# A change to a kernel

A Trainium2 kernel in raw Bass. Each change is traced through the code before it is run; then its result is given, and at the end why.

## The inputs

From the reference program:

~~~python
D_MODEL = 1024
BATCH = 1
SEQ = 512
DEPTH = 4
CTX_LEN = 256
GRID_W = 64
N_MIXERS = 3
EPS = 1e-6
GDN_HEAD_DIM = 128
GDN_QK_HEADS = D_MODEL // GDN_HEAD_DIM
GDN_V_HEADS = 2 * GDN_QK_HEADS
GDN_KEY_DIM = GDN_QK_HEADS * GDN_HEAD_DIM
GDN_VAL_DIM = GDN_V_HEADS * GDN_HEAD_DIM
GDN_CONV_DIM = 2 * GDN_KEY_DIM + GDN_VAL_DIM
GDN_IN_DIM = GDN_CONV_DIM + GDN_VAL_DIM + 4 * GDN_V_HEADS
GDN_CONV_WIDTH = 4
GDN_CHUNK = 64
LRU_WIDTH = D_MODEL
LRU_BLOCKS = 8
LRU_BLOCK = LRU_WIDTH // LRU_BLOCKS
LRU_CONV_WIDTH = 4
LRU_C = 8.0
ATT_HEAD_DIM = 64
ATT_Q_HEADS = D_MODEL // ATT_HEAD_DIM
ATT_KV_HEADS = ATT_Q_HEADS // 4
ATT_GROUP = ATT_Q_HEADS // ATT_KV_HEADS
ATT_Q_DIM = ATT_Q_HEADS * ATT_HEAD_DIM
ATT_KV_DIM = ATT_KV_HEADS * ATT_HEAD_DIM
ATT_IN_DIM = 2 * ATT_Q_DIM + 2 * ATT_KV_DIM
ATT_WINDOW = 128
ATT_BLOCK = 128
ROPE_BASE = 10000.0
N_GDN_LAYERS = (DEPTH + 2) // 3
N_LRU_LAYERS = (DEPTH + 1) // 3
N_ATT_LAYERS = DEPTH // 3
~~~

The reference program's inputs, by name, type and shape:

~~~text
x: float32 [1, 512, 1024]
c: float32 [1, 1024]
ctx: float32 [1, 256, 1024]
c_ctx: float32 [1024]
ada_w: float32 [4, 1024, 3072]
ada_b: float32 [4, 3072]
norm_pre: float32 [4, 1024]
norm_post: float32 [4, 1024]
gdn_w_in: float32 [2, 1024, 6208]
gdn_conv_w: float32 [2, 4, 4096]
gdn_a_log: float32 [2, 2, 16]
gdn_dt_bias: float32 [2, 2, 16]
gdn_g_norm: float32 [2, 128]
gdn_w_out: float32 [2, 2048, 1024]
lru_w_in: float32 [1, 1024, 2048]
lru_conv_w: float32 [1, 4, 1024]
lru_conv_b: float32 [1, 1024]
lru_w_ra: float32 [1, 2, 8, 128, 128]
lru_b_ra: float32 [1, 2, 1024]
lru_w_ri: float32 [1, 2, 8, 128, 128]
lru_b_ri: float32 [1, 2, 1024]
lru_lam: float32 [1, 2, 1024]
lru_w_out: float32 [1, 1024, 1024]
att_w_in: float32 [1, 1024, 2560]
att_sinks: float32 [1, 16]
att_w_out: float32 [1, 1024, 1024]
~~~

## The kernel

This version passes the check below. Parts that the changes do not touch are left out, as marked.

~~~python
from contextlib import ExitStack
import numpy as np
import concourse.bass as bass
from concourse import mybir
F32 = mybir.dt.float32
U32 = mybir.dt.uint32
BF16 = mybir.dt.bfloat16
ACT = mybir.ActivationFunctionType
ALU = mybir.AluOpType
AX = mybir.AxisListType
ds = bass.ds
D = 1024
P = 128
KD = D // P
SEQ, CTX = 512, 256
T = CTX + SEQ
NT = T // P
CT = CTX // P
DEPTH = 4
EPS = 1e-6
PARTS = ((0, CTX), (CTX, T))
GH = 8
# ... lines 23 to 25 left out
AKV, AGRP, AHD, WIN = 4, 4, 64, 128
ROPE_BASE, GRID_W = 10000.0, 64
LNEXP = "natural_log_exp_and_others"
# ... lines 29 to 61 left out
    def __init__(self, env, name, per=1, step=1, loops=1):
# ... lines 63 to 67 left out
        self.sem, self.base = entry
        self.per, self.step, self.n = per, step, 0
        entry[1] += loops * per * step
    def at(self, h, k=None):
        k = self.per if k is None else k
        return h * (self.per * self.step) + (self.base + k * self.step)
# ... lines 74 to 76 left out
def hold(env, eng):
    eng.sem_inc(env.held, 1)
# ... lines 79 to 83 left out
def build(nc, a):
    ctx = ExitStack()
    with ctx:
        env = Env()
        env.raised = []
        env.nc, env.ctx, env.a, env.counted = nc, ctx, a, {}
        env.lead, env.tail_load = {}, {}
        sb = lambda n, s, d=F32: ctx.enter_context(nc.sbuf_tensor(n, s, d))
        env.cst = sb("cst", [P, CST_W])
        env.mask = sb("mask", [P, MASK_W], U32)
        env.vec = sb("vec", [P, 5, P])
        env.mod = sb("mod", [P, DEPTH, 24, 2])
        env.amul = sb("amul", [P, DEPTH, KD, 2])
        env.gmul = sb("gmul", [P, DEPTH, KD, 2])
        env.stat = sb("stat", [P, 8, 16])
        env.epsc = sb("epsc", [P, 4])
        env.identb = sb("identb", [P, P], BF16)
        env.x = sb("x", [P, NT, D])
        env.hT = sb("hT", [P, KD, T])
        env.W = sb("W", [P, 6, KD, P])
        arena_bytes = (nc.sbuf_bytes_remaining() if callable(nc.sbuf_bytes_remaining) else nc.sbuf_bytes_remaining) - 256
        arena_bytes = arena_bytes // 64 * 64
        env.arena_w = arena_bytes // 4
        env.arena = sb("arena", [P, env.arena_w])
        env.ps = ctx.enter_context(nc.psum_tensor("ps", [P, 8, 512], F32))
        env.ident, env.ones, env.upper, env.lower, env.cap_f, env.cap_b, env.perm = (
            env.cst[:, i * P:(i + 1) * P] for i in range(7))
        env.cos, env.sin = (env.cst[:, 7 * P + i * SEQ:7 * P + (i + 1) * SEQ] for i in range(2))
        env.band = env.cst[:, 7 * P + 2 * SEQ:]
        env.m4 = env.mask[:].rearrange("p (two l c) -> p two l c", two=2, l=LEVELS)
        env.held = ctx.enter_context(nc.semaphore("held"))
        env.bar = ctx.enter_context(nc.semaphore("phase_done"))
        phases = [start_phase(env), ada_norm_phase(env)]
        gdn_i = 0
        for l in range(LAYERS_RUN):
# ... lines 119 to 121 left out
            elif l % 3 == 1:
# ... lines 123 to 156 left out
def carve(env, specs):
    o, out = 0, {}
    for name, shape, *count in specs:
        n = int(np.prod(shape))
        views = []
        for _ in range(count[0] if count else 1):
# ... lines 163 to 165 left out
            elif len(shape) == 3:
# ... lines 167 to 172 left out
def flat(ap):
    return ap.rearrange("p a b -> p (a b)")
# ... lines 175 to 179 left out
    env.ada_wsem = [Sig(env, f"ada_w{i}", 1, 16, DEPTH) for i in range(ADA_CHUNKS)]
# ... lines 181 to 237 left out
ADA_ARENA = [("w", (ADA_CHUNKS, KD, 512)), ("cc", (KD, 32)), ("part", (2, 512)), ("sel", (2,)), ("rows", (5, P)), ("junk", (2, D))]
# ... lines 239 to 241 left out
def ada_norm_phase(env):
# ... lines 243 to 259 left out
    def sync(sp):
        with sp.Fori(0, DEPTH - 1) as h:
            for c in range(NCH):
                sp.wait_ge(used.sem, used.at(h, c + 1))
                hold(env, sp)
                ada_load(env, sp, v, wsem, ds(h + 1, 1), c)
        sp.wait_ge(tr.sem, tr.at(0))
    def tensor(pe):
# ... lines 268 to 276 left out
        with pe.Fori(0, DEPTH) as h:
            for c in range(NCH + 1):
# ... lines 279 to 286 left out
                if c >= 1:
# ... lines 288 to 290 left out
                    for m in range(4):
                        mm = pe.matmul(env.ps[:, 2 + i, 2 * m:2 * m + 2], v.part[:, i, m * P:(m + 1) * P], v.sel,
                                       start=True, stop=True)
                    mm.then_inc(summed.sem, 1)
    def scalar(act):
# ... lines 296 to 304 left out
        def layers(lo, hi):
            with act.Fori(lo, hi) as h:
                for c in range(NCH):
                    act.wait_ge(used.sem, used.at(h, c + 1))
                    act.wait_ge(summed.sem, summed.at(h, c + 1 - 2))
                    act.copy(v.part[:, c % 2], env.ps[:, c % 2, :]).then_inc(kept.sem, 1)
# ... lines 311 to 383 left out
class Seq:
    def __init__(self, env, name, keys, step=1, inner=None):
# ... lines 386 to 391 left out
        self.sem, self.base, self.step, self.n = entry[0], entry[1], step, 0
# ... lines 393 to 395 left out
    def at(self, *key):
        if key not in self.place:
            assert key[0] not in self.units, (self.name, key)
            return self.base
        return self.base + self.step * (self.place[key] + 1)
    def up(self, *key):
        assert self.keys[self.n] == key, (self.name, self.keys[self.n], key)
        self.n += 1
# ... lines 404 to 411 stand in the diff
COST = {"0": (1,) * 8, "1": (2,) * 8, "G": (0.52,) * 3, "t": (0.26,) * 3, "k": (0.26,) * 3}
def fill_plan(last):
    plan, done, uses, before, last_in = {}, {}, [], {}, {}
    bank = 6
    for n in range(-2, GU + 1):
        unit, tile = 0 <= n + 1 < GU, n < 2 * GH - 2
        fresh = unit and n >= 0
        short = last and n % 2 == 1
        steps = []
        def add(use, b, lo=0, hi=None):
# ... lines 422 to 429 left out
        wide = ["V0", "V1"] * fresh + ["Z0"] * (fresh and not last)
        order += (["o1"] if last else ["o0", "o1"]) * (0 <= n - 1 < GU)
        order += wide
        if n == -2:
            order = ["X0", "X1", "V0", "V1"] + ["Z0"] * (not last) + ["Z1", "x0", "x1"]
        for use in order:
# ... lines 436 to 438 left out
        at = 0
        for use in normed:
# ... lines 441 to 448 left out
        for i, use in enumerate(small):
# ... lines 450 to 456 left out
        evenly = sum(step[3] for step in steps if step[0][0] != "t") - sum(FILL[:2])
        share = max(evenly / sum(FILL[2:]), 0.5) + 0.001
        spent, goal, at = 0.0, 0.0, 0
        for p in range(POS):
            goal += 99 if p >= POS - 2 else FILL[p] if p < 2 else FILL[p] * share
# ... lines 462 to 473 left out
def gdn_phase(env, l, j):
    a = env.a
    last = l == DEPTH - 1
    LO = CTX if last else 0
    w_in = a["gdn_w_in"][j]
    NEG, KDEC, DCH, COL = range(4)
# ... lines 480 to 491 stand in the diff
    U = range(GU)
    SLOTS = range(-2, GU + 1)
    TILES = range(-2, 2 * GH - 2)
    BOTH = range(2)
    seq = lambda name, keys, step=1: Seq(env, "gdn_" + name, keys, step)
# ... lines 497 to 505 left out
    wx = seq("w_x", [(n,) for n in TILES], 16)
    wv = seq("w_v", [(m,) for m in U], 16)
    wz = seq("w_z", [(m,) for m in U], 16)
    gl = seq("g_row", [(m, d) for m in U for d in BOTH], 16)
    gcap = seq("g_capped", [(m, d) for m in U for d in BOTH])
    garg = seq("g_arg", [(m, d) for m in U for d in BOTH])
    gexp = seq("g_exp", [(m, d) for m in U for d in BOTH])
    eg = seq("eg", [(m, d) for m in U for d in BOTH], 16)
    st = seq("st", [(m,) for m in U], 16)
    ad = Seq(env, "gdn_fill_done", uses, inner=range(GU - 2))
    aev = Seq(env, "gdn_fill_kept", uses, inner=range(GU - 2))
# ... lines 517 to 523 stand in the diff
    inm = seq("inm", [(m, lv, d, k) for m in U for lv in range(LEVELS) for d in BOTH for k in "mt"])
    rf = seq("rf", [(m, k, d) for m in U for k in ("r0", "t1", "t2", "t3") for d in BOTH])
    rev = seq("rev", [(m, i, d) for m in U for i in range(3) for d in BOTH])
    xlo = seq("xlo", [(m, d) for m in U for d in BOTH])
    m1 = seq("m1", [(m, d) for m in U for d in BOTH])
    mtf = seq("mtf", [(m, d) for m in U for d in BOTH])
    qkd = seq("qkd", [(m, d) for m in U for d in BOTH])
    qdd = seq("qdd", [(m, d) for m in U for d in BOTH])
    convx = seq("convx", [(n, i) for n in TILES for i in range(4)])
    convv = seq("convv", [(m, i) for m in U for i in range(4)])
    sx = seq("silu_x", [(n, i) for n in TILES for i in range(1 if last and n % 2 else 0, 2)])
    sv = seq("silu_v", [(m, i) for m in U for i in range(2)])
    sqx = seq("sqx", [(n,) for n in TILES])
    xrs = seq("x_rs", [(n,) for n in TILES])
    nrm = seq("nrm", [(n,) for n in TILES])
    kkn = seq("kkn", [(h,) for h in range(GH)])
# ... lines 540 to 543 left out
    out_at = lambda s: not last or s >= CT
    rve = seq("rve", [(m, s, d, k) for m in U for s in range(NT) for d in BOTH for k in "kv" if (s < NT - 1 if k == "k" else out_at(s))])
    ro = seq("ro", [(m, s, d) for m in U for s in range(NT) for d in BOTH])
# ... lines 547 to 553 left out
    g_tail = [flat(t)[:, i * 256:(i + 1) * 256] for t in v.NAT + v.MF + [v.KK] for i in range(3)]
# ... lines 555 to 565 left out
    def sc_col(kind, c, m, d):
        return v.table[:, (kind * NT + c) * 2 + d, m:m + 1]
# ... lines 568 to 571 left out
    def halves(t):
        return t.rearrange("p (i c) n -> p i (c n)", i=2)
    def cols(c):
        return slice(c * P, (c + 1) * P)
    def padcols(c):
        o = PAD_AT[0] + c * P if c < CT else PAD_AT[1] + (c - CT) * P
# ... lines 578 to 585 stand in the diff
        return -2 if n == -1 else n
    def q_from(n):
        return CTX if last and n % 2 else 0
    first_x = flat(v.OT)[:, 0:D].rearrange("p (k n) -> p k n", k=KD) if l else env.W[:, 0]
    def load_first(sp):
        sp.dma_start(first_x, w_in.rearrange("(k p) n -> p k n", p=P)[:, :, KC_:KC_ + P]).then_inc(*wx.up(-2))
    if l:
        env.lead[l] = (load_first, first_x, wx.sem, wx.at(-2), before[-2, "X1"][0])
# ... lines 594 to 600 left out
    def sync(sp):
        wk = w_in.rearrange("(k p) n -> p k n", p=P)
        def load_x(n):
            h = (n + 2) // 2
            c = (KC_ if n % 2 == 0 else QC) + h * P
            sp.dma_start(env.W[:, 0], wk[:, :, c:c + P]).then_inc(*wx.up(n))
        def load_v(m):
            sp.dma_start(env.W[:, 1], wk[:, :, VC + m * P:VC + (m + 1) * P]).then_inc(*wv.up(m))
        def load_z(m):
# ... lines 610 to 616 stand in the diff
                sp.dma_start(env.W[:, k % 3].rearrange("p a b -> p (a b)"), w_tail[:, k]).then_inc(*tw[k % 3].up(k, "w"))
                sp.dma_start(g_tail[k], a["scratch"][k][:, CTX:CTX + 256]).then_inc(*tw[k % 3].up(k, "g"))
        if l:
            ahead(sp)
        sp.wait_ge(t_set.sem, t_set.at("zero"))
        column = lambda t, d: a[t][j, d:d + 1].rearrange("o n -> n o")
# ... lines 623 to 628 left out
        for d in BOTH:
            sp.dma_start(a["sums"][d], R2[32 * d:32 * d + 16]).then_inc(*t_row.up(d, 0))
            sp.dma_start(a["rows"][d], R5[32 * d:32 * d + 16]).then_inc(*t_row.up(d, 1))
        sp.wait_ge(t_row.sem, t_row.at(1, 1))
        load_g(0)
        for n in SLOTS:
            m = n + 1
            if 0 <= m < GU:
                sp.wait_ge(ro.sem, ro.at(m - 2, NT - 1, 1))
# ... lines 638 to 646 stand in the diff
            if n == GU - 1:
                load_tail(3, 6)
            if n - 1 in U:
                sp.wait_ge(og.sem, og.at(n - 1, 1))
                sp.dma_start(a["scratch"][n - 1][:, LO:T], v.OT[:, (n - 1) % 2, LO:T]).then_inc(*st.up(n - 1))
            if 0 <= m and m + 1 < GU:
# ... lines 653 to 656 left out
            if n == GU - 2:
                sp.wait_ge(st.sem, st.at(n - 1))
                sp.wait_ge(ad.sem, ad.at(n, "Z1"))
                sp.wait_ge(rf.sem, rf.at(m, "t1", 1))
                load_tail(0, 3)
            if n == GU - 1:
                load_tail(6, GU - 2)
                sp.wait_ge(st.sem, st.at(GU - 2))
                load_tail(GU - 2, TAIL_K)
                env.tail_load[l](sp)
        sp.wait_ge(st.sem, st.at(GU - 1))
    def tensor(pe):
        ps = env.ps
        def table(p):
# ... lines 671 to 675 left out
            if p == 5:
                pe.wait_ge(t_dve.sem, t_dve.at("tok1"))
                pe.wait_ge(t_set.sem, t_set.at("hot1"))
                for d in BOTH:
                    mm = pe.matmul(ps[:, 4 + d, 0:NT * 16], hot[:, d], tokT[:, :, 32 * d:32 * d + 16], start=True, stop=True)
# ... lines 681 to 684 left out
        def fill(n, use, i, steps):
            m, part = max(n + 1, 0), int(use[1])
            b, prev = before[n, use]
            t0, t1 = PARTS[part % 2]
            starts = i == 0 or (use == "G0" and q_from(n) and i == CT)
            if starts and prev:
                pe.wait_ge(aev.sem, aev.at(*prev))
            if use[0] in "XVZ":
                slot = "XVZ".index(use[0])
                if i == 0 and (part == 0 or q_from(n) and use[0] == "X" or last and use[0] == "Z"):
# ... lines 695 to 700 left out
            elif use[0] in "ox":
# ... lines 702 to 706 left out
            else:
                c = 3 * part + i
# ... lines 709 to 713 left out
                elif use[0] == "k":
# ... lines 715 to 721 left out
        def forward(lo, hi):
            for k, t, i in tail[lo:hi]:
                if t == 0 and i == 0:
                    pe.wait_ge(tw[k % 3].sem, tw[k % 3].at(k, "g"))
                if k == 0:
                    pe.wait_ge(mtf.sem, mtf.at(GU - 1, t))
# ... lines 728 to 732 left out
        def levels(m, p, sides=BOTH):
# ... lines 734 to 744 left out
            elif p < 15 and p % 2:
                lv = (p - 1) // 2
                s = 1 << lv
                for d in BOTH:
                    pe.wait_ge(inm.sem, inm.at(m, lv - 1, d, "t"))
                    mcol = half_cols(Mb[d], s, d)
# ... lines 751 to 754 left out
            elif p < 15:
# ... lines 756 to 767 left out
            elif p == 15:
                for d in BOTH:
                    pe.wait_ge(inm.sem, inm.at(m, LEVELS - 1, d, "t"))
                    pe.wait_ge(nlo.sem, nlo.at(m, d, "low"))
                    for c in range(NT):
                        for i, part in enumerate((NATb[d][:, c], v.NLOb[d][:, c], NLLb[d][:, c], v.nidb)):
                            pe.matmul(unit(d, c), part, Mb[d][:, c], start=(i == 0), stop=False)
                        mm = pe.matmul(unit(d, c), env.identb[:], env.identb[:], start=False, stop=True)
                    mm.then_inc(*rf.up(m, "r0", d))
            elif p == 16:
                for d in BOTH:
# ... lines 779 to 782 left out
                    mm.then_inc(*rf.up(m, "t1", d))
            elif p == 17:
                for d in BOTH:
                    pe.wait_ge(rev.sem, rev.at(m, 1, d))
                    pe.wait_ge(m1.sem, m1.at(m, d))
                    for c in range(NT):
                        mm = pe.matmul(unit(d, c), Xb[d][:, c], Mb[d][:, c], start=False, stop=True, skip_group_check=True)
                    mm.then_inc(*rf.up(m, "t2", d))
            else:
                for d in sides:
# ... lines 793 to 795 left out
                    mm.then_inc(*rf.up(m, "t3", d))
        def scan(m, p):
            s = p // 3 if p != 1 else 0
            for d in BOTH:
# ... lines 800 to 804 left out
                elif p % 3 == 1:
# ... lines 806 to 811 left out
                    pe.matmul(ps[:, 4 + d, P:2 * P], MT[d][:, c], v.R[:, d] if s else v.vtok[:, c],
                              start=True, stop=True).then_inc(*rv.up(m, s, d))
                else:
# ... lines 815 to 818 left out
                        mm = pe.matmul(ps[:, 4 + d, 2 * P:3 * P], v.ktok[:, c], v.VK[:, d], start=True, stop=True)
                    if not out_at(s):
                        mm.then_inc(*ro.up(m, s, d))
                        continue
                    pe.wait_ge(qkd.sem, qkd.at(m, d))
# ... lines 824 to 830 stand in the diff
                fill(-2, use, i, steps)
        pe.wait_ge(t_pad.sem, t_pad.at("w"))
        project(pe, env, 4, (0, 1)).then_inc(*t_mm.up("rows"))
        for n in SLOTS:
            if n == GU:
                forward(TAIL_LEFT, TAIL_SUM)
            for p in range(POS):
                if n == -2:
                    table(p)
# ... lines 840 to 845 left out
                if n == GU - 1:
# ... lines 847 to 850 left out
    def scalar(act):
        ps = env.ps
        hold(env, act)
        act.preload_act_table_set(LNEXP)
        act.wait_ge(t_ld.sem, t_ld.at("al1"))
        act.activation(alc, alc, ACT.Exp).then_inc(*t_act.up("al"))
        def soft():
            act.wait_ge(t_dve.sem, t_dve.at("abs"))
            act.activation(R1, R1, ACT.Exp, scale=-1.0).then_inc(*t_act.up("e1"))
            act.wait_ge(t_act.sem, t_act.at("e1"))
            act.activation(R1, R1, ACT.Ln, bias=env.epsc[:, 3:4]).then_inc(*t_act.up("l1"))
        def table(p):
            if p == 2:
                act.wait_ge(t_dve.sem, t_dve.at("gcb"))
                act.activation(R5[0:64], R2[0:64], ACT.Exp).then_inc(*t_act.up("eg"))
            if p == 4:
                act.wait_ge(t_dve.sem, t_dve.at("tok1"))
                for d in BOTH:
                    act.activation(tab[:, NEG, :, d], tokT[:, :, 32 * d:32 * d + 16], ACT.Exp).then_inc(*t_act.up(f"neg{d}"))
            if p == 6:
                act.wait_ge(t_dve.sem, t_dve.at("kt1"))
                act.activation(tab[:, KDEC], tab[:, KDEC], ACT.Exp).then_inc(*t_act.up("kdec"))
                for d in BOTH:
                    act.activation(tab[:, DCH, :, d], ps[:, 4 + d, 0:NT * 16].rearrange("p (c n) -> p c n", n=16),
                                   ACT.Exp).then_inc(*t_act.up(f"dch{d}"))
                act.wait_ge(t_act.sem, t_act.at("dch1"))
        def keep(n, use):
            m, part = max(n + 1, 0), int(use[1])
            b = before[n, use][0]
            t0, t1 = PARTS[part % 2]
# ... lines 881 to 887 stand in the diff
            if use[0] == "X":
                act.wait_ge(convx.sem, convx.at(n - 1, 3))
                act.copy(v.pad[:, 0, padded], src).then_inc(*aev.up(n, use))
            elif use[0] == "V":
                act.wait_ge(convv.sem, convv.at(m - 1, 3))
                act.wait_ge(ad.sem, ad.at(n - 1, "t1"))
                act.copy(v.pad[:, 1, padded], src).then_inc(*aev.up(n, use))
# ... lines 895 to 900 stand in the diff
                else:
                    act.wait_ge(qkd.sem, qkd.at(n, 1))
                c = CT if part == 0 and q_from(n) else 0
                act.copy((v.KK if n % 2 == 0 else v.QK)[:, 3 * part + c:3 * part + 3], three[:, c:3]).then_inc(*aev.up(n, use))
            elif use[0] == "k":
                act.wait_ge(ro.sem, ro.at(n, NT - 2, 1))
                act.copy(v.ktok[:, 3 * part:3 * part + 3], three).then_inc(*aev.up(n, use))
            elif use[0] == "t":
                act.wait_ge(rr.sem, rr.at(n, NT - 1, 1))
                act.copy(v.vtok[:, 3 * part:3 * part + 3], three).then_inc(*aev.up(n, use))
            else:
                sc, e = (1.0 / P, 0) if use[0] == "o" else (1.0, 0) if n % 2 == 0 else (float(P), 1)
                act.activation(v.sq[:, t0:t1], src, ACT.Ln, scale=sc, bias=env.epsc[:, e:e + 1]).then_inc(*aev.up(n, use))
                if part == 1:
                    act.wait_ge(aev.sem, aev.at(n, use))
                    done_sig = ors.up(n - 1) if use[0] == "o" else xrs.up(n)
                    lo = LO if use[0] == "o" else q_from(n)
                    act.activation(v.sq[:, lo:T], v.sq[:, lo:T], ACT.Exp, scale=-0.5).then_inc(*done_sig)
        def levels(m, p):
            for d in BOTH:
                if p == 2:
                    act.wait_ge(natd.sem, natd.at(m, d))
                    act.copy(NATb[d], NAT[d]).then_inc(*natb.up(m, d))
                elif p < 15 and p % 2:
# ... lines 925 to 929 left out
                elif p == 15:
                    act.wait_ge(rf.sem, rf.at(m, "r0", d))
                    act.copy(halves(Xb[d]), both_banks(d)).then_inc(*rev.up(m, 0, d))
                elif p == 16:
                    act.wait_ge(rf.sem, rf.at(m, "t1", d))
                    act.copy(halves(Mb[d]), both_banks(d)).then_inc(*rev.up(m, 1, d))
                elif p == 17:
                    act.wait_ge(rf.sem, rf.at(m, "t2", d))
                    act.copy(halves(MTb[d]), both_banks(d)).then_inc(*rev.up(m, 2, d))
# ... lines 939 to 946 stand in the diff
                act.wait_ge(rv.sem, rv.at(m, s, d))
                if s < NT - 1:
                    act.activation(v.VK[:, d], ps[:, 4 + d, P:2 * P], ACT.Copy,
                                   scale=sc_col(KDEC, c, m, d)).then_inc(*rve.up(m, s, d, "k"))
                if out_at(s):
                    act.copy(v.V[:, d], ps[:, 4 + d, P:2 * P]).then_inc(*rve.up(m, s, d, "v"))
        def silu_x(n):
# ... lines 954 to 958 left out
                act.wait_ge(ksd.sem, ksd.at(h - 1))
            else:
                act.wait_ge(qdd.sem, qdd.at(n, 1))
            for i, (t0, t1) in enumerate(PARTS):
                if t0 < q_from(n):
# ... lines 964 to 969 stand in the diff
                act.activation(v.pad[:, 1, PAD_AT[i]:PAD_AT[i] + t1 - t0], v.acc[:, 1, t0 + 2 * i:t1 + 2 * i],
                               ACT.Silu).then_inc(*sv.up(m, i))
        act.wait_ge(t_set.sem, t_set.at("pad"))
        for p in range(2):
            for use in done[-2, p]:
                keep(-2, use)
        soft()
        for n in SLOTS:
            m = n + 1
# ... lines 979 to 991 stand in the diff
                    silu_x(n)
                if p == 14 and m in U:
                    silu_v(m)
                for use in done[n, p] if n > -2 or p >= 2 else []:
                    keep(n, use)
                if p == POS - 1 and m in U:
                    hold(env, act)
                    act.preload_act_table_set(LNEXP)
    def vector(dve):
        ps = env.ps
# ... lines 1002 to 1019 left out
        dve.tensor_copy(hot[:, 0], env.ident[:, P - 1:P].broadcast_to([P, P])).then_inc(*t_set.up("hot0"))
        dve.tensor_copy(hot[:, 1], env.ident[:, 0:1].broadcast_to([P, P])).then_inc(*t_set.up("hot1"))
# ... lines 1022 to 1031 left out
        dve.tensor_tensor(R0, R0, R1, ALU.add).then_inc(*t_dve.up("sp"))
        dve.wait_ge(t_dve.sem, t_dve.at("sp"))
# ... lines 1034 to 1042 left out
        dve.tensor_copy(tokT[:, 0:4], ps[:, 2, :].rearrange("p (c n) -> p c n", n=P)).then_inc(*t_dve.up("tok0"))
        dve.tensor_copy(tokT[:, 4:6], ps[:, 3, 0:2 * P].rearrange("p (c n) -> p c n", n=P)).then_inc(*t_dve.up("tok1"))
        dve.wait_ge(t_dve.sem, t_dve.at("tok1"))
        for d in BOTH:
            dve.tensor_tensor(tab[:, COL, :, d], tokT[:, :, 64 + 32 * d:80 + 32 * d], tokT[:, :, 32 * d:32 * d + 16],
# ... lines 1048 to 1057 left out
        def conv(i, tile, sig, key, lo):
            col = lambda w: convt[:, w, tile:tile + 1]
            acc, pad = v.acc[:, i], v.pad[:, i]
            lo = lo + 2 if lo else 0
            dve.tensor_scalar(acc[:, lo:CONVW], pad[:, lo:CONVW], col(0), None, ALU.mult).then_inc(*sig.up(key, 0))
            for w in range(1, 4):
                dve.wait_ge(sig.sem, sig.at(key, w - 1))
# ... lines 1065 to 1077 stand in the diff
                    wide = lambda t: t.rearrange("p (b s) -> p b s", s=s).unsqueeze(1).broadcast_to([P, NT, 64 // s, s])
                    bank = lambda b: ps[:, b, 0:384].rearrange("p (c b s) -> p c b s", c=NT, s=s)
                    if lv == 0:
                        dve.wait_ge(minit.sem, minit.at(m, d, "t"))
                        dve.wait_ge(inx.sem, inx.at(m, 0, d))
                        src_m, src_t = bank(2 * d), bank(2 * d + 1)
# ... lines 1084 to 1086 left out
                    hold(env, dve)
                    dve.copy_predicated(half_cols(Mb[d], s, d), wide(env.m4[:, d, lv]), src_m).then_inc(*inm.up(m, lv, d, "m"))
                    hold(env, dve)
                    dve.copy_predicated(half_cols(MTb[d], s, 1 - d), wide(env.m4[:, 1 - d, lv]), src_t).then_inc(*inm.up(m, lv, d, "t"))
            elif p == 16:
# ... lines 1092 to 1094 left out
            elif p == 17:
                for d in BOTH:
                    dve.wait_ge(rev.sem, rev.at(m, 1, d))
                    dve.wait_ge(rv.sem, rv.at(m - 1, NT - 1, d))
                    dve.tensor_tensor(halves(MT[d]), halves(MTb[d]), both_banks(d), ALU.add).then_inc(*m1.up(m, d))
            else:
                for d in BOTH:
                    dve.wait_ge(rf.sem, rf.at(m, "t3", d))
                    dve.tensor_tensor(halves(MT[d]), halves(MT[d]), both_banks(d), ALU.add).then_inc(*mtf.up(m, d))
# ... lines 1104 to 1116 stand in the diff
                c = chunk(d, s)
                if p % 3 == 0:
                    dve.wait_ge(rks.sem, rks.at(m, s, d))
                    dve.scalar_tensor_tensor(v.R[:, d], ps[:, 4 + d, 0:P], sc_col(NEG, c, m, d), v.vtok[:, c],
                                             ALU.mult, ALU.add).then_inc(*rr.up(m, s, d))
                else:
                    dve.wait_ge(ro.sem, ro.at(m, s, d))
                    if s == 0:
                        dve.tensor_copy(v.S[:, d], ps[:, 4 + d, 2 * P:3 * P]).then_inc(*rue.up(m, s, d, "s"))
                    elif s < NT - 1:
# ... lines 1127 to 1131 left out
                    if s == LO // P and d == 0:
# ... lines 1133 to 1136 left out
                        dve.tensor_tensor(ot, ot, ps[:, 4 + d, 3 * P:4 * P], ALU.add).then_inc(*rue.up(m, s, d, "o"))
        def finish(m):
            ot = v.OT[:, m % 2, LO:T]
            dve.wait_ge(ors.sem, ors.at(m))
            dve.scalar_tensor_tensor(ot, ot, env.vec[:, 1, GN_ROW + j:GN_ROW + j + 1], v.sq[:, LO:T],
                                     ALU.mult, ALU.mult).then_inc(*og.up(m, 0))
# ... lines 1143 to 1158 stand in the diff
                    dve.wait_ge(aev.sem, aev.at(n, "G1"))
                    dve.tensor_tensor(v.KK, v.KK, v.offneg.unsqueeze(1).broadcast_to([P, NT, P]), ALU.mult).then_inc(*kkn.up(n // 2 + 1))
                if p == 7 and n in TILES:
                    h = (n + 2) // 2
                    dve.wait_ge(aev.sem, aev.at(n, "X1"))
                    dve.wait_ge(sx.sem, sx.at(n - 1, 1))
                    conv(0, h + (8 if n % 2 == 0 else 0), convx, n, q_from(n))
                if p == 9 and n - 1 in U:
                    finish(n - 1)
                if p == 13 and m in U:
                    dve.wait_ge(aev.sem, aev.at(vz(n), "V1"))
                    dve.wait_ge(sv.sem, sv.at(m - 1, 1))
                    conv(1, 16 + m, convv, m, 0)
                if p == 14 and n in TILES:
                    t = v.k if n % 2 == 0 else v.q
# ... lines 1174 to 1179 stand in the diff
        idb = env.ident.unsqueeze(1).broadcast_to([P, NT, P])
# ... lines 1181 to 1196 stand in the diff
                    pool.tensor_tensor(NAT[d], NAT[d], NATb[d], ALU.subtract).then_inc(*nlo.up(m, d, "rest"))
                    pool.wait_ge(nlo.sem, nlo.at(m, d, "rest"))
# ... lines 1199 to 1206 stand in the diff
                pool.wait_ge(og.sem, og.at(n - 1, 0))
                lo = q_from(n)
                pool.tensor_tensor(v.sq[:, lo:T], t[:, lo:T], t[:, lo:T], ALU.mult).then_inc(*sqx.up(n))
            if m in U:
                pool.wait_ge(nrm.sem, nrm.at(n if n % 2 else n - 1))
                pool.wait_ge(eg.sem, eg.at(m, 1))
                for d in BOTH:
                    qd = flat(QD[m % 2][d])[:, LO:T]
                    pool.tensor_tensor(qd, qd, v.q[:, LO:T], ALU.mult).then_inc(*qdd.up(m, d))
# ... lines 1216 to 1219 left out
            if n in U:
# ... lines 1221 to 1223 left out
                ot = v.OT[:, n % 2, LO:T]
                pool.tensor_tensor(v.sq[:, LO:T], ot, ot, ALU.mult).then_inc(*osq.up(n))
    return dict(ahead=ahead, sync=sync, tensor=tensor, scalar=scalar, vector=vector, gpsimd=gpsimd)
def lru_phase(env, l):
# ... lines 1228 to 1234 left out
    env.out_ready = out_ready = [(sig, sig.at("g")) for sig in out_ld]
    w_out = a["lru_w_out"][j].rearrange("(k p) n -> p k n", p=P)
    N = range(LRU_N)
    seq = lambda name, keys, step=1: Seq(env, "lru_" + name, keys, step)
# ... lines 1239 to 1253 left out
    ex = seq("decay", per(*two))
# ... lines 1255 to 1267 left out
    env.lead[l] = (load_first, first_u, wu.sem, wu.at(0), 7)
# ... lines 1269 to 1273 left out
    def sync(sp):
# ... lines 1275 to 1280 left out
        def load_g(n):
            for g in range(4):
                sp.dma_start(v.gw[n % 2][:, g], gw[g % 2][g // 2, n]).then_inc(*wg.up(n, g))
# ... lines 1284 to 1288 left out
        load_g(0)
        for n in N:
            if n + 1 < LRU_N:
# ... lines 1292 to 1296 left out
                load_g(n + 1)
# ... lines 1298 to 1315 left out
        ps = env.ps
# ... lines 1317 to 1349 left out
    def scalar(act):
        ps = env.ps
        act.wait_ge(lamd.sem, lamd.at(0, 4))
        hold(env, act)
        act.preload_act_table_set(LNEXP)
        act.activation(v.lam[:, 1], v.lam[:, 1], ACT.Exp, scale=-1.0).then_inc(lama.sem, 1)
# ... lines 1356 to 1363 left out
        for n in N:
# ... lines 1365 to 1380 left out
            for d in range(2):
                act.activation(v.a[n % 2][:, d], v.r[n % 2][:, d], ACT.Exp, scale=v.lam[:, 6, 8 * d + n:8 * d + n + 1]).then_inc(*ex.up(n, d))
# ... lines 1383 to 1474 left out
def att_plan():
    plan, done, order = {}, {}, []
    for w in range(AKV + 1):
# ... lines 1478 to 1481 left out
        last = {use: max(i for _, u, i, c in steps if u == use) for g, use in uses}
        slots = range(ATT_STEP * (w - 1), ATT_STEP * w) if w < AKV else range(ATT_STEP * (w - 1), ATT_Z_LAST + 1)
        each = sum(step[3] for step in steps) / len(slots)
        spent, goal, at = 0.0, 0.0, 0
        for p in slots:
            for third in range(3):
                goal += each * ATT_THIRDS[third] / sum(ATT_THIRDS)
                here = []
                while at < len(steps) and (spent < goal - 1e-6 or (p == slots[-1] and third == 2)):
                    g, use, i, c = steps[at]
                    here.append((g, use, i, i == last[use]))
# ... lines 1493 to 1498 left out
def att_phase(env, l):
# ... lines 1500 to 1503 left out
    v = carve(env, [(name + "1", shape) for name, shape in both] + [
                    ("rot", (SEQ,)), ("sk", (16,)), ("mx", (2, 4)), ("nm", (2, 4)), ("se", (2, 4)), ("es", (2, 4)),
                    ("sums", (2, 4)), ("rec", (2, 4)), ("s", (4, 640), 2), ("pt", (5, 512), 2), ("bandb", (2, P)),
# ... lines 1507 to 1510 left out
    env.out_ready = out_ready = [(sig, sig.at("g")) for sig in out_ld]
    env.out_ld = out_ld
    w_out = a["att_w_out"][j].rearrange("(k p) n -> p k n", p=P)
    plan, done, order = att_plan()
    seq = lambda name, keys, step=1: Seq(env, "att_" + name, keys, step)
    G = range(AKV)
    TILES = range(AKV * NT)
# ... lines 1518 to 1520 left out
    before = {key: order[i - 2] if i >= 2 else (-1, order[i][1]) for i, key in enumerate(order)}
# ... lines 1522 to 1528 left out
    blocks_of = [(n, i) for n in TILES for i in range(len(blocks(n % NT)))]
# ... lines 1530 to 1545 left out
    sed = seq("sink_arg", [(n,) for n in TILES])
    esd = seq("sink_exp", [(n,) for n in TILES])
    den = seq("den", [(n, k) for n in TILES for k in ("sum", "rec")])
    nrm = seq("prob", [(n, r) for n in TILES for r in range(AGRP)])
    tp = seq("turn", blocks_of)
    te = seq("turned", blocks_of)
    pv = seq("values", [(n,) for n in TILES])
    og = seq("gated", [(n,) for n in TILES])
# ... lines 1554 to 1559 left out
    def turns_at(p, part):
# ... lines 1561 to 1563 left out
        i = part if p % 2 == 0 else 2 + part
        if p % 2 == 0 and part == 2:
# ... lines 1566 to 1572 left out
    first_kv = flat(v.s[0])[:, 0:D].rearrange("p (k n) -> p k n", k=KD)
# ... lines 1574 to 1577 left out
    env.lead[l] = (load_first, first_kv, wkv.sem, wkv.at(0, 1), fill_bank("KV1"))
    def sync(sp):
# ... lines 1580 to 1603 left out
        sp.dma_start(v.sk, flat_dram(a["att_sinks"][j]).partition_broadcast(P)).then_inc(*skl.up("all"))
# ... lines 1605 to 1631 left out
    def tensor(pe):
        ps = env.ps
        pe.wait_ge(cst.sem, cst.at("pdup1"))
        def fill(g, use, i, end):
# ... lines 1636 to 1653 left out
            elif use == "vt":
                mm = pe.transpose(ps[:, b, i * AHD:(i + 1) * AHD], v.kv[AHD:P, i * P:(i + 1) * P], env.ident[AHD:P, AHD:P])
            elif use[0] == "k":
                pe.wait_ge(aev.sem, aev.at(g, "KV1"))
                src = v.kv[0:AHD, lanes(use)]
                mm = pe.matmul(ps[:, b, 0:CTX if use == "kd0" else SEQ], flat(v.pdup if use == "kp" else v.dup)[0:AHD], src,
# ... lines 1660 to 1735 left out
    def scalar(act):
        ps = env.ps
        def keep(g, use):
# ... lines 1739 to 1743 left out
            elif use[0] == "Q":
                act.wait_ge(sc.sem, sc.at(ATT_STEP * (g - 1) - 1, 1))
                act.activation(v.q[g % 2][:, int(use[1]), lanes(use)], src, ACT.Copy, scale=SC).then_inc(*aev.up(g, use))
            elif use == "kd0":
                act.wait_ge(sc.sem, sc.at(ATT_STEP * (g - 1) - 1, 1))
                act.copy(v.k[g % 2][:, 0:CTX], src).then_inc(*aev.up(g, use))
            elif use == "vt":
# ... lines 1751 to 1755 left out
        def exps(p):
# ... lines 1757 to 1759 left out
            for i in range(2):
# ... lines 1761 to 1765 left out
                act.activation(v.s[n % 2][:, r, 0:w], pair_cols(w, i), ACT.Exp, bias=v.nm[:, n % 2, r:r + 1],
                               accum_out=v.sums[:, n % 2, r:r + 1]).then_inc(*ex.up(p, i))
            if pair == 1:
                act.wait_ge(sed.sem, sed.at(n))
                act.activation(v.es[:, n % 2], v.se[:, n % 2], ACT.Exp).then_inc(*esd.up(n))
# ... lines 1771 to 1785 left out
    def vector(dve):
        ps = env.ps
# ... lines 1788 to 1819 left out
        def normalise(n):
            w = len(blocks(n % NT)) * P
            dve.wait_ge(esd.sem, esd.at(n))
            dve.tensor_tensor(v.rec[:, n % 2], v.sums[:, n % 2], v.es[:, n % 2], ALU.add).then_inc(*den.up(n, "sum"))
# ... lines 1824 to 1884 left out
    at = lambda k: env.arena_w // 8 * 8 - (k + 1) * (D + T)
    return (lambda k: env.arena[:, at(k):at(k) + D]), (lambda k: env.arena[:, at(k) + D:at(k) + D + T])
def out_phase(env, l):
# ... lines 1888 to 1891 left out
    last = l == DEPTH - 1
    tiles = list(range(CT, NT)) + ([] if last else list(range(CT)))
# ... lines 1894 to 1898 left out
    order = [(s[0], int(s[1])) for s in (TAIL_ORDER if joint else OUT_ORDER) if int(s[1]) < len(tiles) and not (last and s[0] != "Y")]
    turn = {} if last else TAIL_TURN if joint else OUT_TURN
# ... lines 1901 to 1910 left out
    seq = lambda name, keys, step=1: Seq(env, "out_" + name, keys, step)
# ... lines 1912 to 1917 left out
    env.tail_load[l] = tail_load
# ... lines 1919 to 1928 left out
    xsq = seq("x_square", per(0 if last else 1))
    xvar = seq("x_var", per(0 if last else 1))
    xstd = seq("x_std", per(0 if last else 1))
    xrs = seq("x_rstd", per(0 if last else 1))
    xnd = seq("x_norm", per(0 if last else 1))
    trd = seq("turned", per(0 if last else 1))
    hta = seq("h_act", per(0 if last else 4))
    htd = seq("h_dve", per(0 if last else 4))
    stored = seq("stored", per(1) if last else [], 16)
    def sync(sp):
        g0 = CTX if last else 0
# ... lines 1940 to 1948 left out
        if not last:
            env.lead[l + 1][0](sp)
        if last:
# ... lines 1952 to 1961 left out
    def tensor(pe):
        ps = env.ps
# ... lines 1964 to 1994 left out
        if joint:
            for at, k in enumerate(ks[:KC - 4]):
# ... lines 1997 to 2002 left out
                if at in TAIL_TURN_AT and not last:
# ... lines 2004 to 2024 left out
        if not last:
# ... lines 2026 to 2032 left out
    def scalar(act):
        ps = env.ps
# ... lines 2035 to 2038 left out
        for stage, n in order:
# ... lines 2040 to 2050 left out
            elif stage == "X":
# ... lines 2052 to 2064 left out
    def vector(dve):
        ps = env.ps
# ... lines 2067 to 2073 left out
        for stage, n in order:
# ... lines 2075 to 2092 left out
            elif stage == "X":
# ... lines 2094 to 2109 left out
def kernel(**inputs):
# ... lines 2111 to 2115 left out
    for name in _INS:
        arrays[f"in_{name}"] = np.ascontiguousarray(inputs[name])
        aps[name] = nc.dram_tensor(f"in_{name}", arrays[f"in_{name}"].shape, F32, kind="ExternalInput").ap()
    for name, arr, dt in (("cst", cst, F32), ("mask", mask, U32)):
        arrays[f"in_{name}"] = arr
        aps[name] = nc.dram_tensor(f"in_{name}", arr.shape, dt, kind="ExternalInput").ap()
    aps["rows"] = nc.dram_tensor("decay_rows", (2, 16, T), F32).ap()
    aps["sums"] = nc.dram_tensor("decay_sums", (2, 16, T), F32).ap()
    aps["scratch"] = nc.dram_tensor("gated", (16, P, T), F32).ap()
    aps["out"] = nc.dram_tensor("out_0", (1, SEQ, D), F32, kind="ExternalOutput").ap()
    build(nc, aps)
    return _run(nc, [arrays], core_ids=[0]).results[0]["out_0"]
~~~

## The check

Each version is built for the chip and then run in the instruction-level simulator with its race detector on. The run must end, and the outputs must be finite and agree with the reference within bounds. A version can fail by a data race, a semaphore race, a deadlock, NaN or inf, wrong values, a read of memory that it has not written, or a refusal by the build. The simulator fills memory that was never written with NaN and refuses most reads of bytes that still belong to an earlier tile. The race detector takes semaphore waits and drains, with what follows from them, as order. Queue order serves between TensorE's matmuls and transposes, except in the row-tile case below; on another engine it does not order a compute instruction's write after an earlier compute instruction's read, whatever the distance. It also counts as data races, when nothing orders them, two engines on one PSUM bank and 32-partition quadrant, reads included; two matmuls from different row tiles of one tiling mode into one bank and quadrant; and two Pool instructions in which different Q7 cores both read or both write the same 16 partitions, the cores being counted from each operand's start partition. A wait on an engine's compute instruction covers its earlier compute instructions. Most reads of SBUF or PSUM bytes last written under another tensor's name are refused, padding included.

## Change 1, to the kernel above

~~~diff
--- before.py
+++ after.py
@@ -404,8 +404,9 @@
         return self.sem, self.step
 GU = 2 * GH
 POS = 19
-G_AT = 8
-FILL = (6, 5, 4, 5, 5, 4, 5, 5, 3, 5, 5, 4, 5, 5, 5, 4, 7, 0)
+G_AT = 11
+EXP_AT = 13
+FILL = (5, 5, 4, 5, 5, 4, 5, 5, 3, 5, 5, 4, 5, 5, 5, 4, 7, 0)
 AFTER = {"x": 12, "G": 15, "k": 15, "t": POS - 2}
 FIRST = {"X0": 0, "X1": 1, "V0": 2, "V1": 4, "Z0": 6, "Z1": 8, "x0": 12, "x1": 12, "G0": 16, "G1": 16}
 SPLIT = {2: (8,), 4: (5, 6, 8), 6: (4, 5, 6, 7, 8)}
@@ -480,12 +481,12 @@
     v = carve(env, [("pad", (2, PADW)), ("acc", (2, CONVW)), ("q", (T,)), ("k", (T,)), ("kS", (T,)), ("sq", (T,)),
                     ("vtok", (NT, P)), ("ktok", (NT, P)), ("sz", (2, T)), ("KK", (NT, P)), ("QK", (NT, P)),
                     ("OT", (2, T)), ("S", (2, P)), ("R", (2, P)), ("V", (2, P)), ("VK", (2, P)), ("offneg", (P,)),
-                    ("NAT", (NT, P), 2), ("MF", (NT, P), 2), ("MT", (NT, P), 2), ("QKD", (NT, P), 4),
+                    ("NAT", (NT, P), 2), ("MF", (NT, P), 2), ("MT", (NT, P), 2), ("QKD", (NT, P), 2),
                     ("Xb", (NT, P), 2), ("NATb", (NT, P), 2), ("Mb", (NT, P), 2), ("MTb", (NT, P), 2), ("NLOb", (NT, P), 2), ("nidb", (P,)),
-                    ("gexp", (2, T)), ("table", (4 * NT * 2, 16))])
+                    ("gexp", (2, T), 2), ("table", (4 * NT * 2, 16))])
     XLb, NLLb = ([flat(t).bitcast(BF16)[:, i * T:(i + 1) * T].rearrange("p (c n) -> p c n", c=NT) for t in v.MF] for i in range(2))
     NAT, MF, MT, Xb, NATb, Mb, MTb = v.NAT, v.MF, v.MT, v.Xb, v.NATb, v.Mb, v.MTb
-    QKD = [[v.QKD[2 * u + d] for d in range(2)] for u in range(2)]
+    QKD = v.QKD
     qdw = env.W[:, 3:6].rearrange("p a b c -> p (a b c)").rearrange("p (i c n) -> p i c n", i=4, c=NT)
     QD = [[qdw[:, 2 * u + d] for d in range(2)] for u in range(2)]
     plan, done, uses, before = fill_plan(last)
@@ -517,7 +518,7 @@
     natd = seq("nat", [(m, d) for m in U for d in BOTH])
     natb = seq("natb", [(m, d) for m in U for d in BOTH])
     nlo = seq("nlo", [(m, d, k) for m in U for d in BOTH for k in ("rest", "mid", "low")])
-    minit = seq("minit", [(m, d, k) for m in U for d in BOTH for k in "mt"])
+    minit = seq("minit", [(m, d, k) for m in U for k in "mt" for d in BOTH])
     inx = seq("inx", [(m, lv, d) for m in U for lv in range(LEVELS) for d in BOTH])
     inxe = seq("inxe", [(m, lv, d) for m in U for lv in range(1, LEVELS) for d in BOTH])
     iny = seq("iny", [(m, lv, d) for m in U for lv in range(1, LEVELS) for d in BOTH])
@@ -578,8 +579,8 @@
         return slice(o, o + P)
     tab = v.table.rearrange("p (k c d) n -> p k c d n", k=4, c=NT)
     R0, R1, R2, R3, R5 = (flat(t) for t in (MF[0], MF[1], MT[0], MT[1], NAT[1]))
-    tokT = QKD[0][0]
-    hot = QKD[0][1]
+    tokT = QKD[0]
+    hot = QKD[1]
     sgn, dtc, alc = (env.stat[:, 6, i:i + 1] for i in range(3))
     wraw, wpad = env.W[:, 3, :, 0:64], env.W[:, 4]
     def vz(n):
@@ -610,7 +611,7 @@
             sp.dma_start(env.W[:, 2], wk[:, :, ZC + m * P:ZC + (m + 1) * P]).then_inc(*wz.up(m))
         def load_g(m):
             for d in BOTH:
-                sp.dma_start(v.gexp[:, d], a["sums"][d, m].partition_broadcast(P)).then_inc(*gl.up(m, d))
+                sp.dma_start(v.gexp[m % 2][:, d], a["sums"][d, m].partition_broadcast(P)).then_inc(*gl.up(m, d))
         def load_tail(k0, k1):
             for k in range(k0, k1):
                 sp.wait_ge(td.sem, td.at(k - 3))
@@ -638,9 +639,9 @@
                 sp.wait_ge(qdd.sem, qdd.at(m - 1, 1))
                 for d in BOTH:
                     sp.dma_start(flat(QD[m % 2][d]), a["rows"][d, m].partition_broadcast(P)).then_inc(*eg.up(m, d))
-            if 0 <= m and m + 1 < GU:
-                sp.wait_ge(gexp.sem, gexp.at(m, 1))
-                load_g(m + 1)
+            if n > -2 and n + 2 in U:
+                sp.wait_ge(qkd.sem, qkd.at(n, 1))
+                load_g(n + 2)
             if n + 1 in TILES:
                 sp.wait_ge(ad.sem, ad.at(n, "X1"))
                 load_x(n + 1)
@@ -824,7 +825,7 @@
                     if s > 0:
                         pe.wait_ge(qdd.sem, qdd.at(m, d))
                         pe.matmul(ps[:, 4 + d, 3 * P:4 * P], v.S[:, d], QD[m % 2][d][:, c], start=True, stop=False)
-                    pe.matmul(ps[:, 4 + d, 3 * P:4 * P], v.V[:, d], QKD[m % 2][d][:, c], start=(s == 0),
+                    pe.matmul(ps[:, 4 + d, 3 * P:4 * P], v.V[:, d], QKD[d][:, c], start=(s == 0),
                               stop=True).then_inc(*ro.up(m, s, d))
         for p in range(2):
             for use, i, steps in plan[-2, p]:
@@ -881,7 +882,7 @@
             src = ps[:, b, 0:t1 - t0]
             three = ps[:, b, 0:384].rearrange("p (c n) -> p c n", n=P)
             padded = slice(PAD_AT[part % 2], PAD_AT[part % 2] + t1 - t0)
-            if use[0] == "x" and (part == 0 or q_from(n)):
+            if use[0] == "x" and (part == 0 or q_from(n)) and n == -2:
                 hold(env, act)
                 act.preload_act_table_set(LNEXP)
             act.wait_ge(ad.sem, ad.at(n, use))
@@ -895,6 +896,9 @@
             elif use[0] == "Z":
                 act.wait_ge(og.sem, og.at(m - 2, 1))
                 act.activation(v.sz[:, m % 2, t0:t1], src, ACT.Silu).then_inc(*aev.up(n, use))
+                if part == 0 and n in TILES and n > -2:
+                    hold(env, act)
+                    act.preload_act_table_set(LNEXP)
             elif use[0] == "G":
                 if n % 2 == 0:
                     act.wait_ge(natd.sem, natd.at(n + 1, 1))
@@ -939,8 +943,7 @@
         def decay(m):
             for d in BOTH:
                 act.wait_ge(garg.sem, garg.at(m, d))
-                act.wait_ge(ro.sem, ro.at(m - 2, NT - 1, d))
-                act.activation(flat(QKD[m % 2][d]), v.gexp[:, d], ACT.Exp).then_inc(*gexp.up(m, d))
+                act.activation(v.gexp[m % 2][:, d], v.gexp[m % 2][:, d], ACT.Exp).then_inc(*gexp.up(m, d))
         def values(m, s):
             for d in BOTH:
                 c = chunk(d, s)
@@ -964,6 +967,9 @@
                     continue
                 act.activation((v.k if n % 2 == 0 else v.q)[:, t0:t1], v.acc[:, 0, t0 + 2 * i:t1 + 2 * i],
                                ACT.Silu).then_inc(*sx.up(n, i))
+            if n == -1 or last and n > -2:
+                hold(env, act)
+                act.preload_act_table_set(LNEXP)
         def silu_v(m):
             act.wait_ge(convv.sem, convv.at(m, 3))
             for i, (t0, t1) in enumerate(PARTS):
@@ -979,13 +985,12 @@
             for p in range(POS):
                 if n == -2:
                     table(p)
-                if p == 0 and m in U:
-                    decay(m)
-                bare = n not in TILES or q_from(n)
-                if m in U and p == 1 and bare:
+                if m in U and p == 0:
                     levels(m, 2)
-                elif m in U and p >= 2 and not (p == 2 and bare):
+                elif m in U and p > 2:
                     levels(m, p)
+                if p == EXP_AT and n + 2 in U:
+                    decay(n + 2)
                 if n in U and p % 3 == 1 and p <= 16:
                     values(n, p // 3)
                 if p == 9 and n in TILES:
@@ -1065,13 +1070,7 @@
                 dve.scalar_tensor_tensor(acc[:, lo:CONVW], pad[:, lo + w:w + CONVW], col(w), acc[:, lo:CONVW],
                                          ALU.mult, ALU.add).then_inc(*sig.up(key, w))
         def levels(m, p):
-            if p == 1:
-                for d in BOTH:
-                    dve.wait_ge(kkn.sem, kkn.at(m // 2))
-                    dve.wait_ge(gexp.sem, gexp.at(m, d))
-                    dve.wait_ge(nlo.sem, nlo.at(m - 1, d, "low"))
-                    dve.tensor_tensor(NAT[d], v.KK, QKD[m % 2][d], ALU.mult).then_inc(*natd.up(m, d))
-            elif p < 15:
+            if p < 15:
                 lv = (p - 2) // 2
                 s = 1 << lv
                 for d in BOTH:
@@ -1104,13 +1103,19 @@
         def exponents(m):
             for d in BOTH:
                 dve.wait_ge(gcap.sem, gcap.at(m, d))
-                g = v.gexp[:, d].rearrange("p (c n) -> p c n", c=NT)
+                g = v.gexp[m % 2][:, d].rearrange("p (c n) -> p c n", c=NT)
                 dve.tensor_tensor(g, g, tab[:, COL, :, d, m:m + 1].broadcast_to([P, NT, P]), ALU.add).then_inc(*garg.up(m, d))
+        def matrix(m):
+            for d in BOTH:
+                dve.wait_ge(kkn.sem, kkn.at(m // 2))
+                dve.wait_ge(gexp.sem, gexp.at(m, d))
+                dve.wait_ge(nlo.sem, nlo.at(m - 1, d, "low"))
+                dve.tensor_tensor(flat(NAT[d]), flat(v.KK), v.gexp[m % 2][:, d], ALU.mult).then_inc(*natd.up(m, d))
         def score(m):
             for d in BOTH:
                 dve.wait_ge(aev.sem, aev.at(m - 1 if m % 2 == 0 else m - 2, "G1"))
-                c = LO // P
-                dve.tensor_tensor(QKD[m % 2][d][:, c:NT], QKD[m % 2][d][:, c:NT], v.QK[:, c:NT], ALU.mult).then_inc(*qkd.up(m, d))
+                dve.wait_ge(ro.sem, ro.at(m - 1, NT - 1, d))
+                dve.tensor_tensor(flat(QKD[d])[:, LO:T], v.gexp[m % 2][:, d, LO:T], flat(v.QK)[:, LO:T], ALU.mult).then_inc(*qkd.up(m, d))
         def scan(m, p):
             s = p // 3
             for d in BOTH:
@@ -1143,16 +1148,15 @@
             dve.wait_ge(og.sem, og.at(m, 0))
             dve.wait_ge(aev.sem, aev.at(vz(m - 1), "Z1"))
             dve.tensor_tensor(ot, ot, v.sz[:, m % 2, LO:T], ALU.mult).then_inc(*og.up(m, 1))
-        exponents(0)
         for n in SLOTS:
             m = n + 1
             for p in range(POS):
-                if p == G_AT and m in U and m + 1 in U:
-                    exponents(m + 1)
-                if m in U and (p in (1, 17) or (p >= 2 and p % 2 == 0)):
+                if p == 0 and n in U:
+                    score(n)
+                if p == G_AT and n + 2 in U:
+                    exponents(n + 2)
+                if m in U and (p == 17 or (p >= 2 and p % 2 == 0)):
                     levels(m, p)
-                if p == 1 and n in U:
-                    score(n)
                 if n in U and 2 <= p <= 17 and p % 3 != 1:
                     scan(n, p)
                 if p == 17 and n % 2 == 0 and n + 2 in U:
@@ -1174,6 +1178,8 @@
                     dve.wait_ge(xrs.sem, xrs.at(n))
                     lo = q_from(n)
                     dve.tensor_tensor(t[:, lo:T], t[:, lo:T], v.sq[:, lo:T], ALU.mult).then_inc(*nrm.up(n))
+            if n + 2 in U:
+                matrix(n + 2)
     def gpsimd(pool):
         pool.wait_ge(t_set.sem, t_set.at("hot1"))
         pool.wait_ge(t_dve.sem, t_dve.at("neg"))
@@ -1181,16 +1187,17 @@
         def capped(m):
             for d in BOTH:
                 pool.wait_ge(gl.sem, gl.at(m, 1))
-                g = v.gexp[:, d].rearrange("p (c n) -> p c n", c=NT)
+                g = v.gexp[m % 2][:, d].rearrange("p (c n) -> p c n", c=NT)
                 cap = (env.cap_f, env.cap_b)[d].unsqueeze(1).broadcast_to([P, NT, P])
                 pool.tensor_tensor(g, g, cap, ALU.add).then_inc(*gcap.up(m, d))
-        capped(0)
         for n in SLOTS:
             m = n + 1
             if m in U:
                 for d in BOTH:
+                    pool.wait_ge(rf.sem, rf.at(m - 1, "t2", d))
+                    pool.tensor_copy(Mb[d], idb).then_inc(*minit.up(m, d, "m"))
+                for d in BOTH:
                     pool.wait_ge(rf.sem, rf.at(m - 1, "t3", d))
-                    pool.tensor_copy(Mb[d], idb).then_inc(*minit.up(m, d, "m"))
                     pool.tensor_copy(MTb[d], idb).then_inc(*minit.up(m, d, "t"))
                 for d in BOTH:
                     pool.wait_ge(natb.sem, natb.at(m, d))
@@ -1199,8 +1206,8 @@
                     pool.tensor_copy(v.NLOb[d], NAT[d]).then_inc(*nlo.up(m, d, "mid"))
                     pool.wait_ge(nlo.sem, nlo.at(m, d, "mid"))
                     pool.tensor_tensor(NLLb[d], NAT[d], v.NLOb[d], ALU.subtract).then_inc(*nlo.up(m, d, "low"))
-            if m in U and m + 1 in U:
-                capped(m + 1)
+            if n + 2 in U:
+                capped(n + 2)
             if n in TILES:
                 t = v.k if n % 2 == 0 else v.q
                 pool.wait_ge(sx.sem, sx.at(n, 1))
~~~

### Trace

1. Hunks in order.
- Constants: `G_AT` 8→11, new `EXP_AT = 13`, `FILL[0]` 6→5.
- Carve: `QKD` 4→2 tiles, `gexp` becomes two buffers of `(2, T)`.
- `minit` keys reordered; `tokT`/`hot` are now `QKD[0]`/`QKD[1]`.
- Sync: `load_g(n + 2)` after `qkd.at(n, 1)`.
- PE scan reads `QKD[d]`.
- ACT: table preloads moved, `decay` in place in `gexp[m % 2]` at p 13 of slot m-2, NATb copy at p 0.
- DVE: `matrix(n + 2)` at slot end, `score(n)` at p 0 and out of place, `exponents(n + 2)` at p 11.
- Pool: Mb init waits on "t2", MTb init on "t3"; `capped(n + 2)`.

2. Space and layout. QKD loses 2×768 floats (6144 B) and gexp gains 2×2×768 - 2×768 = 1536 floats (6144 B). The total is unchanged. OT, KK, NAT, MF and MT lie before QKD, so `first_x` and `g_tail` stay put. Xb to nidb move down 1536 floats, gexp[1] sits on the old gexp and table stays. Could the tail load at n = 15, placed at the arena top, meet gexp? It follows `st.at(GU - 2)`, whose DMA waited `og.at(14, 1)` from DVE slot 15 p 9, after `score(15)` at p 0. Even an overlap with gexp is ordered.

3. The gexp ring.
- Unit 0: `load_g(0)` before the loop, capped(0) in Pool slot -2, exponents(0) in DVE slot -2 p 11, decay(0) in ACT slot -2 p 13, matrix(0) at the end of DVE slot -2, score(0) in slot 0.
- Unit 1: at n = -1 the wait `qkd.at(-1, 1)` is the base, and the load fills gexp[1], with no earlier unit in it.
- Unit 2: at n = 0 the load overwrites gexp[0] after `qkd.at(0, 1)`. Readers of unit 0 there are matrix(0) and score(0), both on DVE and both covered. ACT and Pool writes precede matrix(0) through gexp, garg and gcap.
- Middle, n = 7: load 9 into buffer 1 after qkd(7,1), same shape. Last, n = 13: load 15 after qkd(13,1).
- Each of the three in-place passes waits on the one before: gl, gcap, garg, gexp. The ring closes.

4. QKD single pair. Can score(m) overwrite what PE still reads for m-1? `dve.wait_ge(ro.sem, ro.at(m - 1, NT - 1, d))` stands before it, and the last ro of side d follows its last QKD matmul. Its gexp read follows matrix(m)'s wait on `gexp.at(m, d)`, earlier on DVE. PE waits `qkd.at(m, d)` before reading. With last, only LO:T is written, as chunks CT and up were before. Old tokT and hot are read by the table steps of slot -2 p ≤ 6; score(0) is two slots later and behind the G1 evacuation, whose PE matmuls come after those reads in TensorE order.

5. NAT. matrix(m) overwrites NAT after `nlo.at(m - 1, d, "low")`, and Pool reaches "low" only after natb(m-1), the ACT read. For m = 0, NAT[1] is R5: the rows DMA reads it, but sync waits `t_row.at(1, 1)` before load_g(0), and matrix(0) descends from that load. NATb(m) is written by ACT at p 0 of slot m-1; PE reads of the previous unit at p 15 precede rf "r0" to "t2", which ACT waited on in its own p 15 to 17. The t3 lines are left out; step 7 infers its operands.

6. Lost implicit order: level 0 of unit m writes banks 0 to 3, last read on DVE by `mtf` of m-1 at p 18. Formerly natd(m) came after that read. Now matrix(m) is issued after the whole p loop of slot m-2, while mtf(m-1) belongs to slot n = m-2 too (its m is n+1). So natd(m) still follows mtf(m-1), in DVE order, and ACT's natb carries it. A wait on a DVE instruction covers its earlier ones, so this holds.

7. Mb init at "t2". Does t3 read Mb? Its lines are left out. The algebra visible: rev 0 puts residual E in Xb; t1 is added to MTb by m1 and copied to Mb; t2 accumulates Xb with Mb onto t1; rev 2 copies the sum t1+t2 to MTb; t3 is then added to MT. For MT to gain only t2 and the next term, t3 is Xb against MTb. Mb's last read is thus t2, which the new wait covers, while MTb still waits on "t3". DVE reads MTb in m1, and PE's t2 waits `m1`, so that is ordered too. The `minit` keys list m d0, m d1, t d0, t d1, matching the Pool `up` calls; the printed DVE wait on "t" covers "m".

8. KK and QK. For even n, the KK copy waits `natd.at(n + 1, 1)`, done at the end of DVE slot n-1. Then kkn at p 17 and matrix(n + 2) at slot end: (n+2)//2 = n//2+1, the key just raised. For odd n, matrix(n + 2) uses the same kkn. QK in odd slot n waits `qkd.at(n, 1)`, raised at p 0; units n-1 and n are the old QK's users. Both close.

9. Deadlock. ACT slot n p 13 waits garg(n+2), DVE p 11. DVE must first pass conv at p 7 (X1) and `finish(n - 1)` at p 9, which needs ors from keep(o1). If o1 were kept at p ≥ 13 a cycle would form. The order puts o0, o1 before V0, V1, Z0, and conv of V runs at p 13 off V1. X costs 24 and o 3, against about 5 per position, so o1 lands near p 5. The changed `FILL[0]` moves this by one step or so. Exact plan lines are left out, but the margin is wide. In slot -2 there is no finish.
- gcap(n+2): Pool passes rf t3(m-1) from slot n-1, natb(m) from ACT p 0, then gl(n+2). Sync's load needs ro(n-1), qdd(n) from Pool slot n-1, and qkd(n). score(n) needs G1 of slot n-1 or n-2 and ro of slot n-1. No edge returns.
- ACT p 0 waits natd(m) from DVE slot n-1's end, which needs ACT p 13 of slot n-1. Acyclic.
- sqx(n), after capped in Pool, feeds x at p 12 and later, not DVE p 11.

10. ACT table sets. decay's Exp at p 13 follows silu_x at p 9; the preload sits after silu_x (n = -1 or last), after Z0 otherwise, or at x0 for n = -2. A Silu or Exp outside the set would be garbage, but the Trainium skill's ScalarE page says a compiler pass places a load before each activation that needs one, so a badly placed preload costs time. ACT p==2 is now skipped and p 0 runs `levels(m, 2)` once, so natb rises once per key.

11. Operands. `flat(v.KK)` and `v.gexp[m % 2][:, d]` are both [P, 768] in SBUF at partition 0, F32. Pool operands all start at partition 0.

12. Weighing: no fault found. The riskiest new access is the early `pool.tensor_copy(Mb[d], idb)`, closed by `pool.wait_ge(rf.sem, rf.at(m - 1, "t2", d))` given that t3 takes MTb. Next is the p 13 decay wait against finish at p 9, with wide margin. The forecast is a pass.

Verdict before the run: it passes the check (chance of passing: 84 in 100).

### Result

The version failed with a semaphore race.

~~~text
SemaphoreRace: Pool (I-36477) waits for semaphore $135 gdn_g_row >= 48, which can be met by SP (I-162) (incremented it to 32), SP (I-163) (incremented it to 48) and also by SP (I-171) (incremented it to 64), SP (I-172) (incremented it to 80): on hardware the wait may pass after either.
~~~

## Trying a fix

The message is about `gl`, named gdn_g_row, stepped by 16. `load_g(0)` gives SP (I-162) and SP (I-163), bringing it to 32 and 48; `load_g(1)` gives SP (I-171) and SP (I-172), 64 and 80. So the base is 16 and Pool waits in `capped(0)` for `gl.at(0, 1)`, 16 + 2 * 16 = 48. The new `load_g(n + 2)` issues unit 1 at n = -1 behind `qkd.at(-1, 1)`, which is only the base, so both pairs can be in flight and unit 1's increments can fill unit 0's count. The removed wait `gexp.at(m, 1)` had prevented that. From n = 0, `score(n)` follows `matrix(n + 1)`, which descends from that unit's load. One repair is to order each load after the previous pair's completion; SP's own wait on `gl` does so and keeps both buffers.

~~~diff
--- before.py
+++ after.py
@@ -642,4 +642,5 @@
             if n > -2 and n + 2 in U:
                 sp.wait_ge(qkd.sem, qkd.at(n, 1))
+                sp.wait_ge(gl.sem, gl.at(n + 1, 1))
                 load_g(n + 2)
             if n + 1 in TILES:
~~~

At n = -1 SP now waits for 48 before it issues unit 1, so increments to 64 and 80 come after both that Pool's wait counts. Later slots already had that order through `qkd`. The awaited DMAs were issued earlier by SP and need nothing further, so no deadlock edge arises, and no count or space changes. The remaining risk is a hidden second fault: t3's left-out operands beside the earlier `Mb` init, or the moved fill plan. Chance of passing: 79 in 100.

The patched version passed the check.

The run confirms that ordering unit 1's row loads behind unit 0's full count ends the race, and that nothing hidden behind it fails the check; the patched version was not run on a chip. The patch cures the fault. It gives up the overlap of the first two units' row loads; from n = 0 the order was there already. The printed lines show no second place to mend.

## Why change 1 failed

The message says that one wait could be met by two sets of increments. An increment that a wait does not count must be ordered after that wait, or after the increments that it does count; unit 1's loads were ordered after neither. Before the change, SP's wait on `gexp` stood behind Pool's wait on the full count.

A chip would be at risk too. The Trainium skill's DMA page says that early engine completions of a later DMA can fill the count of an earlier one, leaving stale data. Pool could then cap bytes of `gexp[0]` that have not landed (not run).

The trace in hindsight. Step 3 went wrong. It wrote "at n = -1 the wait `qkd.at(-1, 1)` is the base, and the load fills gexp[1], with no earlier unit in it". This cleared the buffer and left the semaphore unchecked, although both units' loads raise the one `gl`. It then took each pass waiting on the one before as closing the ring, without asking whether Pool's first wait needs both DMAs of unit 0.

The removed `sp.wait_ge(gexp.sem, gexp.at(m, 1))` had done two jobs: it freed the single buffer and it ordered the increments of `gl`. The second buffer replaces only the first job. Step 9 looked at the same load only for cycles. Step 12 then ranked the Mb copy as riskiest, and the load was missing from its list.

To carry over. When several DMA loads raise one semaphore and a wait counts only the earlier ones, as with a double-buffered target, check, the first trips included, that the issuing queue waits for the earlier load's full count, or for something that follows from it, before it issues the next. A wait whose key lies before the first unit waits only for the base, so it orders nothing after this sequence's own increments.
